# A change to a kernel

A Trainium2 kernel in raw Bass. Each change is traced through the code before it is run; then its result is given, and at the end why.

## The inputs

From the reference program:

~~~python
D_MODEL = 1024
BATCH = 1
SEQ = 512
DEPTH = 1
GDN_HEADS = 4
GDN_HEAD_DIM = 128
GDN_WIDTH = GDN_HEADS * GDN_HEAD_DIM
CONV_WIDTH = 4
CHUNK = 64
SWA_HEADS = 8
SWA_HEAD_DIM = 64
SWA_WIDTH = SWA_HEADS * SWA_HEAD_DIM
DILATED_PATTERNS = ((128, 1), (512, 4), (2048, 16))
NUM_BUCKETS = 32
MAX_DISTANCE = 2048
MIX_WIDTH = GDN_WIDTH + SWA_WIDTH
IN_SIZES = (GDN_WIDTH, GDN_WIDTH, GDN_WIDTH, GDN_WIDTH, GDN_HEADS, GDN_HEADS,
            SWA_WIDTH, SWA_WIDTH, SWA_WIDTH)
IN_COLS = sum(IN_SIZES)
D_FF = ((-(-8 * D_MODEL // 3)) + 255) // 256 * 256
RMS_EPS = 1e-6
DEPTH_2 = 2
GRID_W = 64
CTX_LEN = 256
HEAD_DIM = 64
Q_BLOCK = 128
ROPE_THETA = 10000.0
EPS = 1e-6
MIX_HALF = D_MODEL // 2
NA_HEADS = MIX_HALF // HEAD_DIM
NA_WIN_R = 8
NA_WIN_C = 16
DA_VDIM = 2 * HEAD_DIM
DA_HEADS = MIX_HALF // DA_VDIM
GQA_Q_HEADS = MIX_HALF // HEAD_DIM
GQA_KV_HEADS = GQA_Q_HEADS // 4
HY_WIDTH = MIX_HALF
HY_EMB_DIM = 33
HY_FILTER_ORDER = 64
HY_FAST_DECAY = 0.3
def setup_inputs(seed=0):
    out = dict(first_inputs(seed))
    for name, value in second_inputs(seed + 1).items():
        if name != "x":
            out[name + "_2"] = value
    return out
def setup_inputs(seed=0):
    import zlib
    import numpy as np
    out = dict(_drawn_inputs(seed))
    spreads = {}
    factors = {'ffn_conv_b_2': 7.279,
     'na_q_gain_2': 8.0,
     'na_k_gain_2': 8.0,
     'na_rpb_2': 64.0,
     'da_q_gain_2': 8.0,
     'da_k_gain_2': 8.0,
     'da_lambda_q1_2': 6.789,
     'da_lambda_k1_2': 5.757,
     'da_lambda_q2_2': 8.0,
     'da_lambda_k2_2': 8.0,
     'da_subln_gain_2': 4.798,
     'gqa_q_gain_2': 8.0,
     'gqa_k_gain_2': 8.0,
     'hy_conv_b_2': 4.462,
     'hy_b2_2': 2.732,
     'hy_freq_2': 8.0}
    for name, (base, spread) in spreads.items():
        noise = np.random.default_rng([zlib.crc32(name.encode()), seed]).standard_normal(out[name].shape)
        drawn = base * np.exp(spread * noise) if base else spread * noise
        out[name] = jnp.asarray(drawn.astype(out[name].dtype))
    for name, factor in factors.items():
        out[name] = (out[name] * factor).astype(out[name].dtype)
    return out
~~~

## The kernel

This version passes the check below. Parts that the changes do not touch are left out, as marked.

~~~python
import concourse.bass as bass
import numpy as np
from concourse import mybir
from concourse.alu_op_type import AluOpType as ALU
from contextlib import ExitStack
F32 = mybir.dt.float32
R32 = mybir.dt.float32r
ACT = mybir.ActivationFunctionType
AX = mybir.AxisListType
P = 128
D = 1024
DT = D // P
S = 512
CTX = 256
T = S + CTX
# ... lines 16 to 18 left out
HD = 64
CHUNK = 64
PAIRS = S // P
# ... lines 22 to 24 left out
GRID_W = 64
WIN_R, WIN_C = 8, 16
EMB, ORDER = 33, 64
BUCKETS = 32
MASKED = -1.0e30
# ... lines 30 to 36 left out
SLOTS = 4
SPLITS = 2
CHUNKS = ((0, 6), (6, 8), (14, 8))
FFN_UNITS = 2 * FT + DT * len(CHUNKS)
LINE = 640
# ... lines 42 to 79 left out
FIRST = {}
UNITS = 0
for _name, _n in STREAM:
    FIRST[_name] = UNITS
    UNITS += _n
ADA = 6 * DT
class Serial:
    def __init__(self, eng, own):
        self.eng, self.own, self.n, self.at, self.per = eng, own, 0, None, 0
    def enter(self, at, per):
        self.at, self.per, self.begin = at, per, self.n
# ... lines 91 to 93 left out
        self.at = None
def link(e, ins):
    e.n += 1
    ins.then_inc(e.own, 1)
    e.eng.wait_ge(e.own, e.n if e.at is None else e.at * e.per + (e.n - e.per))
class Core:
    def __init__(self, nc, ctx, dram):
        self.nc, self.ctx, self.dram = nc, ctx, dram
        self.at = nc.sbuf_base + (-nc.sbuf_base) % 32
# ... lines 103 to 108 left out
        self.mix = self.mix_flat.rearrange("p (t n) -> p t n", t=DT)
        self.mix_lo = self.over(mix_at, "mix_lo", DT * T, R32).rearrange("p (t n) -> p t n", t=DT)
        big_at = self.at
        self.big = self.place("big", 16384)
# ... lines 113 to 120 left out
        self.probs = self.place("probs", 2 * T).rearrange("p (s n) -> p s n", s=2)
        self.params = self.place("params", NPARAM)
        self.eps = self.par("eps")
        ada_at = self.at
# ... lines 125 to 127 left out
        levels_at = max(self.at, ada_at + 4 * (5 * D - CCOL["levels"][1]))
        self.at = levels_at + (-levels_at) % 32
# ... lines 130 to 135 stand in the diff
        self.small = self.place("small", 128)
        self.ps = ctx.enter_context(nc.psum_tensor("ps", [P, 8 * 512], F32))
        self.sems = {}
        self.slot_landed = [self.sem(f"slot_landed_{i}") for i in range(SLOTS)]
        self.unit_done = self.sem("unit_done")
# ... lines 141 to 151 left out
    def over(self, at, name, cols, dtype=F32):
        return self.nc.alloc_sbuf_tensor_at(name, [P, cols], dtype, offset=at)[:, :]
# ... lines 154 to 157 left out
    def sem(self, name):
        if name not in self.sems:
            self.sems[name] = self.ctx.enter_context(self.nc.semaphore(name))
        return self.sems[name]
    def bank(self, b, n=512, off=0):
        return self.ps[:, b * 512 + off:b * 512 + off + n]
# ... lines 164 to 173 left out
    def const(self, name, i=0, n=None):
        return self.consts[:, CCOL[name][0] + i:CCOL[name][0] + i + (n or P)]
# ... lines 176 to 178 left out
    def slot_ready(self, eng, u, loop=None):
        more = 0 if loop is None else loop[0] * (16 * loop[1] // SLOTS)
# ... lines 181 to 184 left out
def split_ahead(k, s, upto):
    upto = min(upto, UNITS)
    for u in range(k.u_next, upto):
        k.slot_ready(s.eng, u)
        if u >= SPLITS:
            s.eng.wait_ge(k.unit_done, u - SPLITS + 1)
        s.eng.copy(k.w_hi[:, u % SPLITS, :], k.ring[:, u % SLOTS, :]).then_inc(k.hi_done, 1)
    k.u_next = max(k.u_next, upto)
# ... lines 193 to 196 left out
def unit_products(k, pe, buf, slot, hi, lo, blocks, widths, ready=None):
# ... lines 198 to 207 left out
def dense_tensor(k, pe, name, tiles, hi, lo, widths, evac, ready=None, nbuf=4, behind=None):
# ... lines 209 to 217 left out
    per = D // width
# ... lines 219 to 234 left out
    for _ in range(times):
# ... lines 236 to 238 left out
    return sum(1 if other in GATHERED else DT for other in NORMS[:norms_before(name)])
def gathered_before(name):
    return (DT - 1) * GATHERED.index(name)
def norm_square(k, s, name, t, src, n, sq=None):
# ... lines 243 to 259 left out
        ins = s.eng.activation(k.small[:, 96:96 + n // P], k.bank(6, n // P), ACT.Sqrt, bias=k.eps)
    else:
        ins = s.eng.activation(k.rstd[:, 0:n], k.ps[:, 6 * 512:6 * 512 + n], ACT.Sqrt, bias=k.eps)
# ... lines 263 to 268 left out
    last = pe.matmul(k.bank(6), k.const("ones_d"), sq[:, t % 2, 0:S], start=t == 0, stop=t == DT - 1)
    if n > S:
        last = pe.matmul(k.bank(7, n - S), k.const("ones_d"), sq[:, t % 2, S:n], start=t == 0, stop=t == DT - 1)
# ... lines 272 to 278 left out
        last = pe.matmul(k.bank(6, 1, b), sq[:, 0, b * P:(b + 1) * P], k.const("ones_d")[:, 0:1], start=True, stop=True)
# ... lines 280 to 282 left out
        last = pe.matmul(k.ps[:, 2048 + b * P:2048 + (b + 1) * P], k.small[:, 104 + b:105 + b].broadcast_to([P, P]),
                         k.const("ident"), start=True, stop=True)
# ... lines 285 to 309 left out
    def lower(t):
        v.eng.wait_ge(k.sem("norm_hi"), c0 + t + 1)
        v.eng.tensor_tensor(lo[:, t, 0:n], bufs[t % 3], k.h_hi[:, t, 0:n].bitcast(F32), ALU.subtract)\
            .then_inc(k.sem("norm_lo"), 1)
        v.eng.wait_ge(k.sem("norm_lo"), c0 + t + 1)
# ... lines 315 to 332 left out
    def __init__(self, k, name, tiles, values, units, width, dst, before, rotated_before, jobs):
        self.k, self.name, self.tiles, self.values, self.units = k, name, tiles, values, units
        self.width, self.dst, self.b, self.r, self.jobs = width, dst, before, rotated_before, jobs
        self.evac = k.sem(name + "_evac")
        self.squares, self.summed = k.sem("head_squares"), k.sem("head_summed")
        self.rooted, self.normed = k.sem("head_rooted"), k.sem("head_normed")
        self.swapped, self.rotated = k.sem("head_swapped"), k.sem("head_rotated")
        n, slots = tiles, [[] for _ in range(max(tiles + units, len(jobs)) + 3)]
        rotates = jobs[0][5]
        for i in range(1, n):
            if rotates and i >= 2:
                slots[i].append(("turn", i - 2, 4))
            slots[i].append(("norm", i - 1, None))
        if rotates:
            slots[n] += [("turn", n - 2, 6)]
            slots[n + 1] += [("norm", n - 1, None)]
            slots[n + 2] += [("turn", n - 1, 6)]
        else:
            for j in range(n - 1, len(jobs)):
                slots[n + (j - n + 1) // 2].append(("norm", j, None))
        self.slots = slots
# ... lines 354 to 423 left out
    def vector(self, v):
        k, n = self.k, self.tiles
        for events in self.slots:
            for what, j, bank in events:
                x, _, gain, _, _, _ = self.jobs[j]
                size = x.shape[-1]
                if what == "norm":
                    v.eng.wait_ge(self.rooted, self.b + j + 1)
                    if j < n:
                        v.eng.wait_ge(self.evac, j + 1)
                    link(v, v.eng.reciprocal(k.rstd[:, 0:size], k.probs[:, j % 2, 0:size]))
                    v.eng.scalar_tensor_tensor(x, x, gain, k.rstd[:, 0:size], ALU.mult, ALU.mult).then_inc(self.normed, 1)
                    v.eng.wait_ge(self.normed, self.b + j + 1)
                else:
                    v.eng.wait_ge(self.swapped, self.r + j + 1)
                    link(v, v.eng.tensor_tensor(k.probs_t[:, 0:S], k.bank(bank), k.const("sin", 0, S), ALU.mult))
                    link(v, v.eng.tensor_tensor(x[:, 0:S], x[:, 0:S], k.const("cos", 0, S), ALU.mult))
                    v.eng.tensor_tensor(x[:, 0:S], x[:, 0:S], k.probs_t[:, 0:S], ALU.add).then_inc(self.rotated, 1)
                    v.eng.wait_ge(self.rotated, self.r + j + 1)
        v.eng.wait_ge(k.unit_done, FIRST[self.values] + self.units)
        for b in range(3):
            link(v, v.eng.tensor_copy(self.dst[:, b, :], k.bank(b, self.width)))
class Attention:
    def __init__(self, k, before, products_before, items):
        self.k, self.b, self.items = k, before, items
        self.scores, self.maxed, self.exps = k.sem("att_scores"), k.sem("att_maxed"), k.sem("att_exps")
        self.normed, self.turned, self.copied = k.sem("att_normed"), k.sem("att_turned"), k.sem("att_copied")
        self.summed, self.stored = k.sem("att_summed"), k.sem("att_stored")
        self.m, n = [], products_before
        for it in items:
            self.m.append(n)
            n += not it["open"]
    def tensor(self, pe, bias_loaded=None):
        k, N = self.k, len(self.items)
# ... lines 458 to 490 left out
    def vector(self, v, between=None):
        k, N = self.k, len(self.items)
        for i in range(N + 3):
# ... lines 494 to 501 left out
            if 1 <= i <= N:
# ... lines 503 to 508 left out
                    link(v, v.eng.tensor_tensor(k.small[:, 8 + j:9 + j], k.small[:, 8 + j:9 + j], it["factor"], ALU.mult))
                if it["adds"]:
                    ins = v.eng.scalar_tensor_tensor(pr, pr, k.small[:, 8 + j:9 + j], k.turns[(i - 2) % 3][:, 0:n],
                                                     ALU.mult, ALU.add)
                else:
                    ins = v.eng.tensor_scalar(pr, pr, k.small[:, 8 + j:9 + j], None, ALU.mult)
                ins.then_inc(self.normed, 1)
                v.eng.wait_ge(self.normed, self.b + i)
            if i >= 3 and not self.items[i - 3]["open"]:
                it, m = self.items[i - 3], self.m[i - 3]
                v.eng.wait_ge(self.summed, m + 1)
                v.eng.tensor_copy(it["out"], k.bank(6 + m % 2, P)[it["rows"]]).then_inc(self.stored, 1)
                v.eng.wait_ge(self.stored, m + 1)
    def scalar(self, s):
        k, N = self.k, len(self.items)
        for i in range(N + 2):
            if i >= 2 and not self.items[i - 2]["open"]:
                n = P * len(self.items[i - 2]["values"])
                m = self.m[i - 2]
                s.eng.wait_ge(self.turned, m + 1)
                if m >= self.m[0] + 1:
                    s.eng.wait_ge(self.summed, m)
                s.eng.copy(k.probs_t[:, 0:n], k.ps[:, 2048:2048 + n]).then_inc(self.copied, 1)
            if i < N:
                n = P * len(self.items[i]["values"])
                s.eng.wait_ge(self.maxed, self.b + i + 1)
                if i >= 3:
                    if self.items[i - 3]["open"]:
                        s.eng.wait_ge(self.normed, self.b + i - 1)
                    else:
                        s.eng.wait_ge(self.turned, self.m[i - 3] + 1)
# ... lines 540 to 545 stand in the diff
    def lower(t):
        v.eng.wait_ge(k.sem("norm_hi"), c0 + t + 1)
        v.eng.tensor_tensor(lo[:, t, 0:S], k.sq[:, t % 2, 0:S], k.h_hi[:, t, 0:S].bitcast(F32),
                            ALU.subtract).then_inc(k.sem("norm_lo"), 1)
        v.eng.wait_ge(k.sem("norm_lo"), c0 + t + 1)
# ... lines 551 to 557 left out
def plain_norm_scalar(k, s, name):
    norm_root(k, s, name, S)
    c0 = DT * LOWERED.index(name)
    for t in range(DT):
        s.eng.wait_ge(k.sem("norm_scaled"), c0 + t + 1)
        s.eng.copy(k.h_hi[:, t, 0:S], k.sq[:, t % 2, 0:S]).then_inc(k.sem("norm_hi"), 1)
MIXES = ["mix1", "mix_e", "mix_o"]
def mix_split_scalar(k, s, name, n):
    for t in range(DT):
        s.eng.copy(k.h_hi[:, t, 0:n], k.mix[:, t, 0:n]).then_inc(k.sem("mix_hi"), 1)
def mix_split_vector(k, v, name, n):
    c0 = DT * MIXES.index(name)
    for t in range(DT):
        v.eng.wait_ge(k.sem("mix_hi"), c0 + t + 1)
        v.eng.tensor_tensor(k.mix_lo[:, t, 0:n], k.mix[:, t, 0:n], k.h_hi[:, t, 0:n].bitcast(F32), ALU.subtract)\
            .then_inc(k.sem("mix_lower"), 1)
def post_norm_vector(k, v, name, m, gain):
    rstd = norm_rstd(k, v, name, S)
    for t in range(DT):
# ... lines 577 to 590 stand in the diff
        v.eng.wait_ge(k.unit_done, FIRST[name] + j + 1)
        for q, (a, b) in enumerate(parts):
            base = 1024 * (j % 3)
            ins = v.eng.scalar_tensor_tensor(k.x[:, j, a:b], k.ps[:, base + a:base + b], k.mod[:, layer, 16 + j, q:q + 1],
                                             k.x[:, j, a:b], ALU.mult, ALU.add)
            if q == len(parts) - 1:
                ins.then_inc(evac, 1)
                v.eng.wait_ge(evac, j + 1)
# ... lines 599 to 603 left out
class Ffn:
    def __init__(self, k, name, layer, n, ada, norm, total=None):
        self.k, self.name, self.layer, self.n, self.total = k, name, layer, n, total
        self.parts = ((0, S), (S, n)) if n > S else ((0, S),)
        self.u0, self.ada, self.norm = FIRST[name], ada, norm
        self.lin, self.act, self.taps = k.sem(name + "_lin"), k.sem(name + "_act"), k.sem(name + "_taps")
        self.hidden, self.upper, self.ready = k.sem(name + "_hidden"), k.sem(name + "_upper"), k.sem(name + "_ready")
        self.added = k.sem(name + "_added")
        if layer is not None:
            self.w, self.b = COL[f"ffn_w{layer}"][0], COL[f"ffn_b{layer}"][0]
# ... lines 614 to 617 left out
    def ada_load(self, s, n, it=0):
        if self.ada is None or n >= ADA:
            return
        k, at = self.k, ADA * self.ada + n
# ... lines 622 to 633 left out
    def ada_tile(self, v, n, it=0):
        if self.ada is None:
            return
        k, at = self.k, ADA * self.ada + n
# ... lines 638 to 652 left out
        for scale in (8, 32):
# ... lines 654 to 725 left out
def ffn_vector(f, v):
    k, n = f.k, f.n
    for c, (m0, nm) in enumerate(CHUNKS):
# ... lines 729 to 756 left out
        per = (2 * (2 * len(f.parts) - 1) if f.layer is not None else 0) + (2 if f.ada is not None else 0)
# ... lines 758 to 766 left out
        for j in range(DT):
            buf = 1024 * (j % 3)
            v.eng.wait_ge(k.unit_done, u + 2 * nm + j + 1)
            if f.layer is None:
                if c == 0:
                    ins = v.eng.tensor_copy(f.total[:, j, :], k.bank(2 * (j % 3)))
                else:
                    ins = v.eng.tensor_tensor(f.total[:, j, :], k.bank(2 * (j % 3)), f.total[:, j, :], ALU.add)
            else:
                for q, (a, b) in enumerate(f.parts):
                    ins = v.eng.scalar_tensor_tensor(k.x[:, j, a:b], k.ps[:, buf + a:buf + b],
# ... lines 778 to 805 left out
def attn_views(k):
    return (k.view(k.big, 0, 4, T), k.view(k.big, 4 * T, 4, T), k.view(k.big, 8 * T, 6, HALF))
def dil_views(k):
    return (k.view(k.big, 0, 4, S), k.view(k.big, 2048, 4, S), k.view(k.big, 4096, 4, HALF),
# ... lines 810 to 826 stand in the diff
    bias = k.view(k.big, 12 * T, 8, 14 * GRID_W)
    out = []
    for i in (4, 5, 0, 1, 2, 3):
        for h in range(8):
            r, t = slice(HD * (h % 2), HD * (h % 2) + HD), h // 2
            vals = [val[:, b, t * P:(t + 1) * P] for b in range(6)]
            blk = slice(i * P, (i + 1) * P)
            if i < 4:
                out.append(item(q[r, t, blk], [(key[r, t, 0:S], 0), (key[r, t, S:T], S)],
                                [(k.const("flip"), bias[:, h, (6 - 2 * i) * GRID_W:(6 - 2 * i) * GRID_W + S], 0)],
                                vals, k.mix[r, t, blk], rows=r))
            else:
                out.append(item(q[r, t, blk], [(key[r, t, S:T], 0)], [], vals[4:], k.mix[r, t, blk], rows=r))
    return out
def na_mask_vector(k, v, i):
    if 6 <= i < 14:
        if i == 6:
            v.eng.wait_ge(k.sem("na_bias"), 256)
# ... lines 845 to 876 stand in the diff
                      [(q[:, t, :], k.const("heads64"), k.par("na_q"), "eps_query", float(HD), False) for t in range(4)]
                      + [(key[:, t, :], k.const("heads64"), k.par("na_k"), "eps", 1.0, False) for t in range(4)]
                      + [(k.mix[:, 4 + t, :], k.const("heads128"), k.par("subln"), "eps_subln", SUBLN, False)
                         for t in range(4)])
def diff_project(k):
    q, key, val = attn_views(k)
    return Projection(k, "w_diff_qk", 8, "w_diff_v", 4, HALF, val, 8, 0,
                      [(q[:, t, :], k.const("heads64"), k.par("da_q"), "eps_query", float(HD), True) for t in range(4)]
                      + [(key[:, t, :], k.const("heads64"), k.par("da_k"), "eps", 1.0, True) for t in range(4)])
def gqa_project(k):
    q, key, val = gqa_views(k)
# ... lines 888 to 928 left out
def start_scalar(k, s):
    s.eng.wait_ge(k.loaded, 32)
    s.eng.wait_ge(k.sem("lam_sums"), 1)
    s.eng.activation(k.small[:, 114:116], k.bank(7, 2), ACT.Exp).then_inc(k.sem("lam_exps"), 1)
    s.eng.wait_ge(k.sem("lam_exps"), 1)
def values_vector(k, v, name, units, dst, width, blocks):
    v.eng.wait_ge(k.unit_done, FIRST[name] + units)
    for b in range(blocks):
        link(v, v.eng.tensor_copy(dst[:, b, :], k.bank(b, width)))
def dil_project_tensor(k, pe):
    dense_tensor(k, pe, "w_dil_qk", 8, k.h_hi, k.lo1, (S,), k.sem("dil_project_evac"), (k.sem("norm_lo"), 0))
    pe.wait_ge(k.sem("dil_project_evac"), 8)
    pe.wait_ge(k.sem("dil_tables"), 48)
    hot, rel, logs = k.big[0:BUCKETS, 10240:10240 + LINE], k.big[0:BUCKETS, 10880:10888], k.big[0:1, 10888:10888 + LINE]
    for off, n, b in ((0, 512, 6), (512, LINE - 512, 7)):
        pe.matmul(k.ps[0:8, b * 512:b * 512 + n], rel, hot[:, off:off + n], start=True, stop=False)
        last = pe.matmul(k.ps[0:8, b * 512:b * 512 + n], k.consts[0:1, CCOL["ones"][0]:CCOL["ones"][0] + 8],
                         logs[:, off:off + n], start=False, stop=True)
    last.then_inc(k.sem("dil_lines"), 1)
    for u in range(4):
# ... lines 949 to 961 stand in the diff
    s.eng.wait_ge(k.sem("dil_lines_out"), 16)
    s.eng.dma_start(dil_views(k)[3], bass.AP(k.dram["lines"], 0, [[1, P], [LINE, 8], [1, S]])).then_inc(k.sem("dil_bias"), 16)
def gdn_project_tensor(k, pe):
    slot = FIRST["w_gdn_gates"] % SPLITS
    pe.wait_ge(k.lo_done, FIRST["w_gdn_gates"] + 1)
    for b in range(DT):
        w = slice(b * GATES, (b + 1) * GATES)
        last = products(pe, k.ps[0:GATES, 512:2 * 512], (k.w_hi[:, slot, w], k.w_lo[:, slot, w]),
                        (k.h_hi[:, b, 0:S], k.lo1[:, b, 0:S]), b == 0, b == DT - 1)
    last.then_inc(k.unit_done, 1)
# ... lines 972 to 980 left out
def gdn_project_scalar(k, s):
# ... lines 982 to 991 left out
    def root(j):
# ... lines 993 to 995 left out
        s.eng.activation(k.probs[:, j % 2, 0:S], k.bank(5 + 2 * (j % 2)), ACT.Sqrt, bias=k.par("eps_delta" if j < 4 else "eps"),
                         scale=float(P) if j < 4 else 1.0).then_inc(k.sem("head_rooted"), 1)
    for j in range(16):
# ... lines 999 to 1001 left out
        src = k.bank(2 * (j % 4))
# ... lines 1003 to 1034 left out
    beta, _, soft = gate_rows(k)
# ... lines 1036 to 1041 left out
        link(s, s.eng.activation(soft, soft, ACT.Exp, scale=-1.0))
        s.eng.activation(soft, soft, ACT.Ln, bias=k.par("one")[DECAYS]).then_inc(k.sem("gates_exp"), 1)
# ... lines 1044 to 1071 left out
    beta, y, _ = gate_rows(k)
    if j == 3:
        pe.wait_ge(k.sem("gates_rows"), 1)
        for row, at, bank in ((y, DECAYS, 1), (beta, slice(0, GH), 3)):
# ... lines 1076 to 1086 left out
        for bank, tile, left in ((0, 8 + h, "masks_v_left"), (1, 4 + h, "masks_k_left")):
# ... lines 1088 to 1095 left out
        base = 2 + 3 * (h % 2)
# ... lines 1097 to 1107 left out
        blk = slice(4 * h, 4 * h + 4)
        v.eng.wait_ge(k.sem("masks_exp"), 3 * h + 3)
        link(v, v.eng.tensor_tensor(m["a"][:, blk, :], m["a"][:, blk, :], mats(k.const("later")), ALU.mult))
        link(v, v.eng.tensor_tensor(m["at"][:, blk, :], m["at"][:, blk, :], mats(k.const("upto")), ALU.mult))
    for h in range(GH):
        blk = slice(4 * h, 4 * h + 4)
# ... lines 1114 to 1126 left out
        blk = slice(4 * h, 4 * h + 4)
# ... lines 1128 to 1130 left out
        base = 2 + 3 * (h % 2)
        for dst, b in ((m["a"][:, blk, :], base), (m["at"][:, blk, :], base + 1),
                       (m["egc"][:, h, :].rearrange("p (b n) -> p b n", b=4), base + 2)):
# ... lines 1134 to 1153 left out
        blk = slice(4 * h, 4 * h + 4)
# ... lines 1155 to 1162 left out
    link(v, v.eng.tensor_tensor(dst, all_blocks(k.const("ident")), dst, ALU.subtract))
# ... lines 1164 to 1219 left out
        blk = slice(4 * h, 4 * h + 4)
# ... lines 1221 to 1429 left out
        for n, (table, src) in enumerate((("cos", "z"), ("sin", "z"), ("cos", "even"), ("sin", "odd"))):
# ... lines 1431 to 1457 left out
    for n, (src, table) in enumerate((("yc", "inverse_cos"), ("ys", "inverse_sin"))):
# ... lines 1459 to 1473 left out
def sync_program(k, sp):
    d = k.dram
    for half, landed in enumerate(k.x_loaded):
        tiles = slice(half * DT // 2, (half + 1) * DT // 2)
# ... lines 1478 to 1481 left out
    for name, n in STREAM:
        u0 = FIRST[name]
        def load(a, it=0):
            if u0 + a >= SLOTS:
                sp.wait_ge(k.lo_done, it * SLOTS + (u0 + a - SLOTS + 1))
            sp.dma_start(k.ring[:, (u0 + a) % SLOTS, :], d[name][it * SLOTS + a]).then_inc(k.slot_landed[(u0 + a) % SLOTS], 16)
# ... lines 1488 to 1492 left out
        for a in range(looped * SLOTS, n):
            load(a)
            if u0 + a == SLOTS - 1:
                for dst, src in ((k.consts[:, 0:early], d["consts"][:, 0:early]),
                                 (k.consts[:, late:NCONST], d["consts"][:, late:NCONST]), (k.x[:, :, S:T], d["ctx"])):
                    sp.dma_start(dst, src).then_inc(k.loaded_late, 16)
# ... lines 1499 to 1501 left out
def gpsimd_program(k, pool):
    def lower(a, it=0):
# ... lines 1504 to 1514 stand in the diff
    act.dma_start(k.big[0:BUCKETS, 10880:10888], d["rel_bias"]).then_inc(hot, 16)
    act.dma_start(k.big[0:1, 10888:10888 + LINE], d["log_counts"]).then_inc(hot, 16)
def load_na_bias(k, act):
    bias = k.view(k.big, 12 * T, 8 * 14, GRID_W)
    wide = 2 * GRID_W - 1
# ... lines 1520 to 1524 left out
def load_hyena_net(k, act):
    b, d = hy_views(k), k.dram
    for name, src in (("w1", "hy_w1"), ("w2", "hy_w2"), ("w3", "hy_w3"), ("feats", "feats")):
        act.dma_start(b[name], d[src]).then_inc(k.sem("hy_net_loaded"), 16)
def load_hyena_tables(k, act):
    b, d = hy_views(k), k.dram
    for name, src, landed in (("w4", "hy_w4", "hy_tables"), ("decay", "decay", "hy_tables"),
                              ("cos", "dft_cos", "hy_transforms"), ("sin", "dft_sin", "hy_transforms")):
        act.dma_start(b[name], d[src]).then_inc(k.sem(landed), 16)
def tensor_program(k, pe):
    start_tensor(k, pe)
    k.after(pe, "start")
# ... lines 1537 to 1544 stand in the diff
    k.after(pe, "gdn_project")
    gdn_masks_tensor(k, pe)
# ... lines 1547 to 1562 left out
    ffn_tensor(ffn1(k), pe, norm_lo("norm2"))
# ... lines 1564 to 1581 stand in the diff
    hy_turn_tensor(k, pe)
    k.after(pe, "hy_turn")
# ... lines 1584 to 1592 left out
def scalar_program(k, act):
    s = Serial(act, k.sem("scalar_own"))
    end = lambda stage: stage_end(k, act, k.scalar_stages, stage)
# ... lines 1596 to 1602 left out
    split_ahead(k, s, SPLITS)
    end("start")
    plain_norm_scalar(k, s, "norm1")
# ... lines 1606 to 1612 stand in the diff
    end("gdn_project")
    gdn_masks_scalar(k, s)
# ... lines 1615 to 1638 left out
    end("ffn1_post")
    modulate_scalar(k, s, "mod_a0", 0, 0, T)
# ... lines 1641 to 1652 stand in the diff
    along_scalar(k, s, "w_out_e", k.sem("mix_e_evac"), "mod_f0", k.x, T)
    end("mix_e_out")
# ... lines 1655 to 1658 left out
    modulate_scalar(k, s, "mod_a1", 1, 0, T)
    end("mod_a1")
# ... lines 1661 to 1667 stand in the diff
    load_hyena_tables(k, act)
    hy_turn_scalar(k, s)
# ... lines 1670 to 1684 left out
def vector_program(k, dve):
    v = Serial(dve, k.sem("vector_own"))
    end = lambda stage: stage_end(k, dve, k.vector_stages, stage)
# ... lines 1688 to 1694 left out
    plain_norm_vector(k, v, "norm1", "g_mix_pre", k.lo1)
# ... lines 1696 to 1702 stand in the diff
    end("gdn_project")
# ... lines 1704 to 1728 left out
    modulate_vector(k, v, "mod_a0", k.lo2, T)
# ... lines 1730 to 1740 stand in the diff
    residual_vector(k, v, "w_out_e", 0, T, k.sem("mix_e_evac"), "mod_f0")
# ... lines 1742 to 1746 left out
    modulate_vector(k, v, "mod_a1", k.lo2, T)
# ... lines 1748 to 1754 stand in the diff
    end("hy_turn")
# ... lines 1756 to 1768 left out
    end("ffn3")
# ... lines 1770 to 1775 stand in the diff
            sync_program(k, sp)
        @block.gpsimd
        def _(pool):
            gpsimd_program(k, pool)
        @block.tensor
        def _(pe):
            tensor_program(k, pe)
        @block.scalar
        def _(act):
            scalar_program(k, act)
        @block.vector
        def _(dve):
            vector_program(k, dve)
def constants():
# ... lines 1790 to 1792 left out
    same = i // CHUNK == j // CHUNK
# ... lines 1794 to 1807 left out
    first = np.clip(cq - WIN_C // 2, 0, GRID_W - WIN_C)
    out["na_mask"][:] = np.where((ck >= first) & (ck < first + WIN_C), 0, MASKED)
    t = np.arange(S)
    pairs = HD // 4
# ... lines 1812 to 1837 left out
    tiles = lambda a: np.ascontiguousarray(a.reshape(4, P, -1).transpose(1, 0, 2).astype(f))
# ... lines 1839 to 1841 left out
def by_output(w, blocks=DT):
# ... lines 1843 to 1847 left out
    per = 1024 // n
# ... lines 1849 to 1853 left out
    first, out = alternate(gate, up), []
    for m0, nm in CHUNKS:
        out.append(first[2 * m0:2 * (m0 + nm)])
        rows = np.zeros((DT, P, D), np.float32)
# ... lines 1858 to 1862 left out
def padded(a, first=0):
# ... lines 1864 to 1904 left out
    both = lambda v: np.repeat(cols(v), 2, axis=1)
# ... lines 1906 to 1931 left out
def kernel(**inputs):
# ... lines 1933 to 1940 left out
    dram["lines"] = nc.dram_tensor("bias_lines", (8, LINE), F32)
    dram["out"] = nc.dram_tensor("out_0", (P, DT, S), F32, kind="ExternalOutput").ap()
# ... lines 1943 to 1946 left out
~~~

## The check

Each version is built for the chip and then run in the instruction-level simulator with its race detector on. The run must end, and the outputs must be finite and agree with the reference within bounds. A version can fail by a data race, a semaphore race, a deadlock, NaN or inf, wrong values, a read of memory that it has not written, or a refusal by the build. The simulator fills memory that was never written with NaN and refuses most reads of bytes that still belong to an earlier tile.

## Change 1, to the kernel above

~~~diff
--- before.py
+++ after.py
@@ -130,6 +130,8 @@
         self.turns = [self.probs[:, 0, :], self.probs[:, 1, :],
                       self.over(levels_at - 4 * T, "probs_third", T)]
         self.ada = self.over(ada_at, "ada_place", 5 * D).rearrange("p (s n) -> p s n", s=5)
+        self.pair_probs = [self.probs.rearrange("p s n -> p (s n)"), self.over(ada_at, "pair_probs", 2 * T)]
+        self.pair_turned = self.over(ada_at + 4 * 2 * T, "pair_turned", 4 * T)
         self.consts = self.place("consts", NCONST)
         self.mod_flat = self.place("mod", 2 * 96)
         self.mod = self.mod_flat.rearrange("p (l n s) -> p l n s", l=2, s=2)
@@ -540,6 +542,174 @@
                 s.eng.activation(k.turns[i % 3][:, 0:n], k.ps[:, 1024 * (i % 2):1024 * (i % 2) + n], ACT.Exp,
                                  bias=k.small[:, i % 4:i % 4 + 1],
                                  accum_out=k.small[:, 4 + i % 4:5 + i % 4]).then_inc(self.exps, 1)
+class PairAttention:
+    def __init__(self, k, pairs, width, before=None):
+        self.k, self.pairs, self.width = k, pairs, width
+        self.scores, self.maxed, self.exps = k.sem("pair_scores"), k.sem("pair_maxed"), k.sem("pair_exps")
+        self.inverted, self.scaled, self.mixed = k.sem("pair_inverted"), k.sem("pair_scaled"), k.sem("pair_mixed")
+        self.turned, self.summed, self.stored = k.sem("pair_turned"), k.sem("pair_summed"), k.sem("pair_stored")
+        self.copied = (k.sem("pair_copied_a"), k.sem("pair_copied_b"))
+        self.first = before.last if before is not None else dict(pairs=0, parted=0, scaled=0, mixed=0, chunks=0, copies=(0, 0))
+        self.joined = [sum(it["joined"] for it in pairs[:p]) for p in range(len(pairs))]
+        self.wide = [sum(it["keys"].shape[-1] > S for it in pairs[:p]) for p in range(len(pairs) + 1)]
+        self.parted = k.sem("pair_parted")
+        chunks, copies = self.first["chunks"], list(self.first["copies"])
+        self.chunks, self.use, self.freed, N = {}, {}, [], len(pairs)
+        for p in range(1, N + 2):
+            for h in range(2):
+                if h == 1 and p >= 2:
+                    self.use[(p - 2, 2)] = len(self.freed)
+                    self.freed.append((self.stored, self.nth(p - 1)))
+                if p <= N and (h == 0 or not pairs[p - 1]["joined"]):
+                    self.use[(p - 1, h)], self.chunks[(p - 1, h)] = len(self.freed), []
+                    for b in range(0, pairs[p - 1]["blocks"], 3):
+                        chunks, copies[h] = chunks + 1, copies[h] + 1
+                        self.chunks[(p - 1, h)].append((len(self.freed), b, min(b + 3, pairs[p - 1]["blocks"]), chunks, copies[h]))
+                        self.freed.append((self.copied[h], copies[h]))
+        joined = sum(it["joined"] for it in pairs)
+        self.last = dict(pairs=self.nth(N), parted=self.first["parted"] + self.wide[N], mixed=self.first["mixed"] + joined, chunks=chunks, copies=tuple(copies),
+                         scaled=self.first["scaled"] + 2 * N - joined)
+    def nth(self, p):
+        return self.first["pairs"] + p
+    def score_at(self, p, h):
+        base = 1536 * (p % 2)
+        return base if h == 0 else base + (768 if self.pairs[p]["keys"].shape[-1] > 512 else 512)
+    def probs(self, p, h):
+        return self.k.pair_probs[p % 2][:, h * self.width:h * self.width + self.pairs[p]["keys"].shape[-1]]
+    def probs_turned(self, p, h, a, b):
+        at = (2 * (p % 2) + h) * self.width
+        return self.k.pair_turned[:, at + a * P:at + b * P]
+    def small(self, p, first, h):
+        at = first + 2 * (p % 2) + h
+        return self.k.small[:, at:at + 1]
+    def turn_bank(self, use):
+        return 6 + use % 2
+    def reuse(self, pe, use):
+        if use >= 2:
+            pe.wait_ge(*self.freed[use - 2])
+    def score(self, pe, p):
+        k, it = self.k, self.pairs[p]
+        n = it["keys"].shape[-1]
+        if p >= 2:
+            if self.pairs[p - 2]["bias"] is None:
+                pe.wait_ge(self.exps, 2 * self.nth(p - 1))
+            else:
+                pe.wait_ge(self.maxed, 2 * self.nth(p - 1))
+        def piece(h, a, b):
+            r, at = slice(HD * h, HD * h + HD), self.score_at(p, h)
+            return pe.matmul(k.ps[:, at + a:at + b], it["q"][r], it["keys"][r, a:b], start=True, stop=True)
+        if n <= S:
+            piece(0, 0, n)
+            last = piece(1, 0, n)
+        else:
+            piece(0, 0, S)
+            piece(1, 0, n - S).then_inc(self.parted, 1)
+            piece(1, n - S, n)
+            pe.wait_ge(self.parted, self.first["parted"] + self.wide[p] + 1)
+            last = piece(0, S, n)
+        last.then_inc(self.scores, 1)
+    def turn(self, pe, p, h):
+        k, it = self.k, self.pairs[p]
+        if it["joined"]:
+            pe.wait_ge(self.mixed, self.first["mixed"] + self.joined[p] + 1)
+        else:
+            pe.wait_ge(self.scaled, self.first["scaled"] + 2 * p - self.joined[p] + h + 1)
+        for use, a, b, _, _ in self.chunks[(p, h)]:
+            self.reuse(pe, use)
+            src = self.probs(p, 1 if it["joined"] else h)
+            for i in range(a, b):
+                last = pe.transpose(k.bank(self.turn_bank(use), P, (i - a) * P), src[:, i * P:(i + 1) * P], k.const("ident"))
+            last.then_inc(self.turned, 1)
+    def sum(self, pe, p):
+        k, it, use = self.k, self.pairs[p], self.use[(p, 2)]
+        for h in range(1 if it["joined"] else 2):
+            pe.wait_ge(self.copied[h], self.chunks[(p, h)][-1][4])
+        self.reuse(pe, use)
+        out, n = self.turn_bank(use) * 512, it["blocks"]
+        for b, val in enumerate(it["values"]):
+            if it["joined"]:
+                last = pe.matmul(k.ps[:, out:out + P], val, self.probs_turned(p, 0, b, b + 1), start=b == 0, stop=b == n - 1)
+            else:
+                for h in range(2):
+                    r = slice(HD * h, HD * h + HD)
+                    last = pe.matmul(k.ps[r, out:out + P], val[:, r], self.probs_turned(p, h, b, b + 1), start=b == 0,
+                                     stop=b == n - 1)
+        last.then_inc(self.summed, 1)
+    def tensor(self, pe):
+        N = len(self.pairs)
+        for p in range(N + 2):
+            if p < N:
+                self.score(pe, p)
+            if 1 <= p <= N:
+                self.turn(pe, p - 1, 0)
+            if p >= 2:
+                self.sum(pe, p - 2)
+            if 1 <= p <= N and not self.pairs[p - 1]["joined"]:
+                self.turn(pe, p - 1, 1)
+    def scalar(self, s):
+        k, N = self.k, len(self.pairs)
+        for p in range(N + 1):
+            if p >= 1:
+                for use, a, b, turned, _ in self.chunks[(p - 1, 0)]:
+                    s.eng.wait_ge(self.turned, turned)
+                    s.eng.copy(self.probs_turned(p - 1, 0, a, b), k.bank(self.turn_bank(use), (b - a) * P))\
+                        .then_inc(self.copied[0], 1)
+            if p < N:
+                it, n = self.pairs[p], self.pairs[p]["keys"].shape[-1]
+                for h in range(2):
+                    s.eng.wait_ge(self.maxed, 2 * self.nth(p) + (2 if it["bias"] is None else h + 1))
+                    at = self.score_at(p, h)
+                    src, sign = (k.ps[:, at:at + n], 1.0) if it["bias"] is None else (self.probs(p, h), -1.0)
+                    s.eng.activation(self.probs(p, h), src, ACT.Exp, bias=self.small(p, 0, h), scale=sign,
+                                     accum_out=self.small(p, 4, h)).then_inc(self.exps, 1)
+    def vector(self, v):
+        k, N = self.k, len(self.pairs)
+        def invert(p, h):
+            it = self.pairs[p]
+            v.eng.wait_ge(self.exps, 2 * self.nth(p) + h + 1)
+            if it["joined"] and h == 1:
+                link(v, v.eng.reciprocal(self.small(p, 8, h), self.small(p, 4, h)))
+                ins = v.eng.tensor_tensor(self.small(p, 8, h), self.small(p, 8, h), it["factor"], ALU.mult)
+            else:
+                ins = v.eng.reciprocal(self.small(p, 8, h), self.small(p, 4, h))
+            ins.then_inc(self.inverted, 1)
+        for p in range(N + 2):
+            if p < N:
+                it, n = self.pairs[p], self.pairs[p]["keys"].shape[-1]
+                v.eng.wait_ge(self.scores, self.nth(p) + 1)
+                for h in range(2):
+                    at = self.score_at(p, h)
+                    if it["bias"] is None:
+                        ins = v.eng.tensor_reduce(self.small(p, 0, h), k.ps[:, at:at + n], AX.X, ALU.max, negate=True)
+                    else:
+                        ins = v.eng.tensor_tensor_reduce(self.probs(p, h), k.ps[:, at:at + n], it["bias"][h], 1.0, -MASKED,
+                                                         ALU.add, ALU.min, self.small(p, 0, h))
+                    ins.then_inc(self.maxed, 1)
+            if p >= 2:
+                v.eng.wait_ge(self.summed, self.nth(p - 2) + 1)
+                v.eng.tensor_copy(self.pairs[p - 2]["out"], k.bank(self.turn_bank(self.use[(p - 2, 2)]), P))\
+                    .then_inc(self.stored, 1)
+            if p < N:
+                invert(p, 0)
+            if 1 <= p <= N and not self.pairs[p - 1]["joined"]:
+                for use, a, b, turned, _ in self.chunks[(p - 1, 1)]:
+                    v.eng.wait_ge(self.turned, turned)
+                    v.eng.tensor_copy(self.probs_turned(p - 1, 1, a, b), k.bank(self.turn_bank(use), (b - a) * P))\
+                        .then_inc(self.copied[1], 1)
+            if p < N:
+                invert(p, 1)
+                if self.pairs[p]["joined"]:
+                    v.eng.wait_ge(self.inverted, 2 * self.nth(p) + 2)
+                    v.eng.wait_ge(self.scaled, self.first["scaled"] + 2 * p - self.joined[p] + 1)
+                    v.eng.scalar_tensor_tensor(self.probs(p, 1), self.probs(p, 1), self.small(p, 8, 1), self.probs(p, 0),
+                                               ALU.mult, ALU.add).then_inc(self.mixed, 1)
+        v.eng.wait_ge(self.stored, self.nth(N))
+    def gpsimd(self, pool):
+        for p, it in enumerate(self.pairs):
+            for h in range(1 if it["joined"] else 2):
+                pool.wait_ge(self.inverted, 2 * self.nth(p) + h + 1)
+                pool.tensor_scalar(self.probs(p, h), self.probs(p, h), self.small(p, 8, h), 1.0, ALU.mult, ALU.mult)\
+                    .then_inc(self.scaled, 1)
 def plain_norm_vector(k, v, name, gain, lo):
     rstd = norm_rstd(k, v, name, S)
     c0 = DT * LOWERED.index(name)
@@ -577,14 +747,6 @@
         link(v, v.eng.scalar_tensor_tensor(m[:, t, 0:S], m[:, t, 0:S], k.par(gain, t), rstd,
                                           ALU.mult, ALU.mult))
         v.eng.tensor_tensor(k.x[:, t, 0:S], k.x[:, t, 0:S], m[:, t, 0:S], ALU.add).then_inc(k.sem("x_updated"), 1)
-def copy_out_scalar(k, s, name, tiles, dst, width, evac, scale=None):
-    for j in range(tiles):
-        s.eng.wait_ge(k.unit_done, FIRST[name] + j + 1)
-        split_ahead(k, s, FIRST[name] + j + 1 + SPLITS)
-        w = width(j)
-        src = k.ps[:, 1024 * (j % 4):1024 * (j % 4) + w]
-        s.eng.activation(dst(j), src, ACT.Copy, scale=1.0 if scale is None else scale(j)).then_inc(evac, 1)
-        s.eng.wait_ge(evac, j + 1)
 def residual_vector(k, v, name, layer, n, evac, norm):
     parts = ((0, S), (S, n)) if n > S else ((0, S),)
     for j in range(DT):
@@ -810,17 +972,18 @@
             k.view(k.big, 6144, 8, S))
 def item(q, keys, bias, values, out, rows=slice(0, P), factor=None, adds=False, is_open=False):
     return dict(q=q, keys=keys, bias=bias, values=values, out=out, rows=rows, factor=factor, adds=adds, open=is_open)
-def dil_items(k):
+def pair(q, keys, values, out, bias=None, factor=None):
+    return dict(q=q, keys=keys, values=values, blocks=len(values), out=out, bias=bias, factor=factor,
+                joined=factor is not None)
+def dil_pairs(k):
     q, key, val, bias = dil_views(k)
     out = []
-    for h in range(8):
-        r, t = slice(HD * (h % 2), HD * (h % 2) + HD), h // 2
+    for t in range(4):
         for i in range(4):
             n = (i + 1) * P
             blk = slice(i * P, n)
-            out.append(item(q[r, t, blk], [(key[r, t, 0:n], 0)],
-                            [(k.const("flip"), bias[:, h, S - n:S], 0)],
-                            [val[:, b, t * P:(t + 1) * P] for b in range(i + 1)], k.mix[r, 4 + t, blk], rows=r))
+            out.append(pair(q[:, t, blk], key[:, t, 0:n], [val[:, b, t * P:(t + 1) * P] for b in range(i + 1)],
+                            k.mix[:, 4 + t, blk][:, ::-1], bias=[bias[:, 2 * t + h, S - n:S] for h in range(2)]))
     return out
 def na_items(k):
     q, key, val = attn_views(k)
@@ -845,32 +1008,26 @@
         bias = k.view(k.big, 12 * T + (i - 6) * 14 * GRID_W, 14, GRID_W)
         v.eng.tensor_tensor(bias, bias, k.const("na_mask", 0, GRID_W).unsqueeze(1).broadcast_to([P, 14, GRID_W]),
                             ALU.add).then_inc(k.sem("na_masked"), 1)
-def diff_items(k):
+def diff_pairs(k):
     q, key, val = attn_views(k)
     out = []
     for t in range(4):
         vals = [val[:, b, t * P:(t + 1) * P] for b in range(6)]
         for i in range(6):
             blk = slice(i * P, (i + 1) * P)
-            for sub in range(2):
-                r = slice(HD * sub, HD * sub + HD)
-                keys = [(key[r, t, 0:S], 0), (key[r, t, S:T], S)] if i < 4 else [(key[r, t, S:T], 0)]
-                out.append(item(q[r, t, blk], keys, [], vals if i < 4 else vals[4:], k.mix[:, 4 + t, blk],
-                                factor=k.small[:, 116:117] if sub else None, adds=sub == 1, is_open=sub == 0))
+            out.append(pair(q[:, t, blk], key[:, t, 0:T] if i < 4 else key[:, t, S:T], vals if i < 4 else vals[4:],
+                            k.mix[:, 4 + t, blk], factor=k.small[:, 116:117]))
     return out
 def gqa_views(k):
     return k.view(k.big, 0, 4, T), k.view(k.big, 4 * T, 1, T), k.view(k.big, 5 * T, 6, P)
-def gqa_items(k):
+def gqa_pairs(k):
     q, key, val = gqa_views(k)
-    out = []
-    for t in range(4):
-        for e in range(2):
-            r = slice(HD * e, HD * e + HD)
-            for i in range(4):
-                blk = slice(i * P, (i + 1) * P)
-                out.append(item(q[r, t, blk], [(key[r, 0, 0:S], 0), (key[r, 0, S:T], S)], [],
-                                [val[:, b, :] for b in range(6)], k.mix[r, t, blk], rows=r))
-    return out
+    return [pair(q[:, t, i * P:(i + 1) * P], key[:, 0, 0:T], [val[:, b, :] for b in range(6)],
+                 k.mix[:, t, i * P:(i + 1) * P]) for t in range(4) for i in range(4)]
+def pair_stages(k):
+    dil = PairAttention(k, dil_pairs(k), S)
+    diff = PairAttention(k, diff_pairs(k), T, dil)
+    return dict(dil=dil, diff=diff, gqa=PairAttention(k, gqa_pairs(k), T, diff))
 def na_project(k):
     q, key, val = attn_views(k)
     return Projection(k, "w_na_qk", 8, "w_na_v", 4, HALF, val, 16, 8,
@@ -949,13 +1106,23 @@
         values_unit(k, pe, "w_dil_v", k.lo1, 4, HALF, u)
 def dil_project_vector(k, v):
     v.eng.wait_ge(k.sem("dil_lines"), 1)
-    v.eng.tensor_copy(k.big[0:8, 11528:11528 + LINE], k.ps[0:8, 6 * 512:6 * 512 + LINE]).then_inc(k.sem("dil_lines_kept"), 1)
+    v.eng.tensor_scalar(k.big[0:8, 11528:11528 + LINE], k.ps[0:8, 6 * 512:6 * 512 + LINE], -1.0, None, ALU.mult)\
+        .then_inc(k.sem("dil_lines_kept"), 1)
     v.eng.wait_ge(k.sem("dil_lines_kept"), 1)
     values_vector(k, v, "w_dil_v", 4, dil_views(k)[2], HALF, 4)
 def dil_project_scalar(k, s):
     q, key, _, _ = dil_views(k)
-    copy_out_scalar(k, s, "w_dil_qk", 8, lambda j: (q if j < 4 else key)[:, j % 4, :], lambda j: S,
-                    k.sem("dil_project_evac"), lambda j: HD ** -0.5 if j < 4 else 1.0)
+    evac = k.sem("dil_project_evac")
+    for j in range(8):
+        s.eng.wait_ge(k.unit_done, FIRST["w_dil_qk"] + j + 1)
+        split_ahead(k, s, FIRST["w_dil_qk"] + j + 1 + SPLITS)
+        src = k.bank(2 * (j % 4))
+        if j < 4:
+            s.eng.activation(q[:, j, :].rearrange("p (b n) -> p b n", b=4)[:, :, ::-1], src.rearrange("p (b n) -> p b n", b=4),
+                             ACT.Copy, scale=-HD ** -0.5).then_inc(evac, 1)
+        else:
+            s.eng.copy(key[:, j - 4, :], src).then_inc(evac, 1)
+        s.eng.wait_ge(evac, j + 1)
     s.eng.wait_ge(k.sem("dil_lines_kept"), 1)
     s.eng.dma_start(k.dram["lines"].ap(), k.big[0:8, 11528:11528 + LINE]).then_inc(k.sem("dil_lines_out"), 16)
     split_ahead(k, s, FIRST["w_dil_v"] + 4 + SPLITS)
@@ -1504,11 +1671,21 @@
         pool.wait_ge(k.hi_done, it * SLOTS + (a + 1))
         pool.tensor_tensor(k.w_lo[:, a % SPLITS, :], k.ring[:, a % SLOTS, :], k.w_hi[:, a % SPLITS, :].bitcast(F32),
                            ALU.subtract).then_inc(k.lo_done, 1)
-    with pool.Fori(0, UNITS // SLOTS) as it:
-        for a in range(SLOTS):
-            lower(a, it)
-    for a in range(UNITS // SLOTS * SLOTS, UNITS):
-        lower(a)
+    def lower_units(first, end):
+        loops = (end - first) // SLOTS
+        if loops >= 2:
+            with pool.Fori(0, loops) as it:
+                for a in range(SLOTS):
+                    lower(first + a, it)
+            first += loops * SLOTS
+        for a in range(first, end):
+            lower(a)
+    done = 0
+    for stage, values, units in (("dil", "w_dil_v", 4), ("diff", "w_diff_v", 4), ("gqa", "w_gqa_v", 1)):
+        lower_units(done, FIRST[values] + units + SPLITS)
+        done = FIRST[values] + units + SPLITS
+        k.pairs[stage].gpsimd(pool)
+    lower_units(done, UNITS)
 def load_distance_tables(k, act):
     hot, d = k.sem("dil_tables"), k.dram
     act.dma_start(k.big[0:BUCKETS, 10240:10240 + LINE], d["buckets"]).then_inc(hot, 16)
@@ -1537,8 +1714,7 @@
     norm_gathered_sum(k, pe, "norm1", S)
     dil_project_tensor(k, pe)
     k.after(pe, "dil_project")
-    pe.wait_ge(k.sem("dil_bias"), 16)
-    Attention(k, 0, 0, dil_items(k)).tensor(pe)
+    k.pairs["dil"].tensor(pe)
     k.after(pe, "dil_attend")
     pe.wait_ge(k.loaded_late, 48)
     gdn_project_tensor(k, pe)
@@ -1564,18 +1740,18 @@
     norm_tensor(k, pe, "mod_a0", T)
     diff_project(k).tensor(pe, k.lo2, norm_lo("mod_a0"))
     k.after(pe, "diff_project")
-    Attention(k, 32, 32, diff_items(k)).tensor(pe)
+    k.pairs["diff"].tensor(pe)
     k.after(pe, "diff_attend")
     na_project(k).tensor(pe, k.lo2)
     k.after(pe, "na_project")
-    Attention(k, 80, 56, na_items(k)).tensor(pe, (k.sem("na_masked"), 8))
+    Attention(k, 0, 0, na_items(k)).tensor(pe, (k.sem("na_masked"), 8))
     k.after(pe, "na_attend")
     dense_tensor(k, pe, "w_out_e", DT, k.h_hi, k.mix_lo, (S, CTX), k.sem("mix_e_evac"), mix_lower("mix_e"), nbuf=3)
     norm_gathered_sum(k, pe, "mod_f0", T)
     ffn_tensor(Ffn(k, "w_ffn2", 0, T, 1, "mod_a1"), pe, norm_lo("mod_f0"))
     gqa_project(k).tensor(pe, k.lo2, norm_lo("mod_a1"))
     k.after(pe, "gqa_project")
-    Attention(k, 128, 104, gqa_items(k)).tensor(pe)
+    k.pairs["gqa"].tensor(pe)
     k.after(pe, "gqa_attend")
     dense_tensor(k, pe, "w_hy", 12, k.h_hi, k.lo2, (S,), k.sem("hy_taps_done"), behind=lambda j: hy_net_tensor(k, pe, j))
     k.after(pe, "hy_project")
@@ -1606,7 +1782,7 @@
     end("norm1")
     dil_project_scalar(k, s)
     end("dil_project")
-    Attention(k, 0, 0, dil_items(k)).scalar(s)
+    k.pairs["dil"].scalar(s)
     end("dil_attend")
     act.wait_ge(k.loaded_late, 48)
     gdn_project_scalar(k, s)
@@ -1641,12 +1817,12 @@
     end("mod_a0")
     diff_project(k).scalar(s)
     end("diff_project")
-    Attention(k, 32, 32, diff_items(k)).scalar(s)
+    k.pairs["diff"].scalar(s)
     end("diff_attend")
     na_project(k).scalar(s)
     end("na_project")
     load_na_bias(k, act)
-    Attention(k, 80, 56, na_items(k)).scalar(s)
+    Attention(k, 0, 0, na_items(k)).scalar(s)
     end("na_attend")
     mix_split_scalar(k, s, "mix_e", T)
     end("mix_e_split")
@@ -1661,7 +1837,7 @@
     gqa_project(k).scalar(s)
     end("gqa_project")
     load_hyena_net(k, act)
-    Attention(k, 128, 104, gqa_items(k)).scalar(s)
+    k.pairs["gqa"].scalar(s)
     end("gqa_attend")
     hy_project_scalar(k, s)
     end("hy_project")
@@ -1696,7 +1872,8 @@
     end("norm1")
     dil_project_vector(k, v)
     end("dil_project")
-    Attention(k, 0, 0, dil_items(k)).vector(v)
+    dve.wait_ge(k.sem("dil_bias"), 16)
+    k.pairs["dil"].vector(v)
     end("dil_attend")
     dve.wait_ge(k.loaded_late, 48)
     gdn_project_vector(k, v)
@@ -1730,11 +1907,11 @@
     end("mod_a0")
     diff_project(k).vector(v)
     end("diff_project")
-    Attention(k, 32, 32, diff_items(k)).vector(v)
+    k.pairs["diff"].vector(v)
     end("diff_attend")
     na_project(k).vector(v)
     end("na_project")
-    Attention(k, 80, 56, na_items(k)).vector(v, lambda i: na_mask_vector(k, v, i))
+    Attention(k, 0, 0, na_items(k)).vector(v, lambda i: na_mask_vector(k, v, i))
     end("na_attend")
     mix_split_vector(k, v, "mix_e", T)
     end("mix_e_split")
@@ -1748,7 +1925,7 @@
     end("mod_a1")
     gqa_project(k).vector(v)
     end("gqa_project")
-    Attention(k, 128, 104, gqa_items(k)).vector(v)
+    k.pairs["gqa"].vector(v)
     end("gqa_attend")
     hy_project_vector(k, v)
     end("hy_project")
@@ -1770,6 +1947,7 @@
 def build(nc, dram):
     with ExitStack() as ctx:
         k = Core(nc, ctx, dram)
+        k.pairs = pair_stages(k)
         block = ctx.enter_context(nc.Block())
         @block.sync
         def _(sp):
~~~

### Trace

1. Hunks in order.
- `Core`: `pair_probs[0]` is `probs` flattened; `pair_probs[1]` (1536 words) and `pair_turned` (3072 words) overlay `ada_at`.
- `PairAttention`: twelve `pair_*` semaphores; scores in banks 0–5, transposes and sums in banks 6–7; `small[:, 0:12]`; a GpSimd part.
- `copy_out_scalar` removed.
- `dil_pairs`, `diff_pairs`, `gqa_pairs`, `pair_stages` replace three item lists.
- `dil_project_*`: bias lines negated; `q` negated and reversed per 128-block.
- `gpsimd_program`: lowering cut into four runs around three attentions.
- Engine programs: new calls, `dil_bias` wait moved from TensorE to VectorE, remaining `Attention` counters start at `0, 0`.
- `build`: `k.pairs` created.

2. Overlay extent, in words from `ada_at`. For dil (`width` 512) the top is 1536 + 4·512 = 3584. For diff only h = 0 is written: 1536 + 3·768 = 3840. For gqa it is 4608, inside the 5120 words that `ada` already covers. Dil runs before the GDN stage, so 3584 must stay below `levels_at`; lines 125–127 and `CCOL["levels"]` are left out. Every read of `probs(p, h)` and `probs_turned` follows a write of the same columns under the same name in the same pair.

3. Score layout. Narrow pairs: p = 0 uses banks 0 and 1, p = 1 starts at 1536, banks 3 and 4. Wide pairs (n = 768), base 0: `piece(0,0,512)` bank 0; `piece(1,0,256)` columns 768–1023, bank 1; `piece(1,256,768)` bank 2; `piece(0,512,768)` columns 512–767, bank 1. No matmul crosses a bank. Do two row tiles meet in bank 1? The Trainium skill, "PSUM — Partial Sum Buffer", says different row tiles must be synchronised on one bank. `pe.wait_ge(self.parted, first + wide[p] + 1)` stands between them: value 1 at diff p = 0, 16 at the last wide diff pair, 17 to 32 in gqa. Each piece is a single `start=True` matmul, so cleared bits cost nothing.

4. Two readers on score banks. Without bias ScalarE waits `maxed` ≥ 2·nth(p)+2, after both VectorE reductions. With bias ScalarE reads SBUF only, after `maxed` ≥ 2·nth(p)+h+1. TensorE rewrites the banks at p after 2·nth(p−1): dil p = 2 waits `maxed` 2, gqa p = 2 (first 40) waits `exps` 82, the count after pair 1·0 of that stage, 2·40+2. That matches the last reader in both forms.

5. Reuse of `probs`. Pair p overwrites the buffer that `turn(p-2, h)` reads. Both turns of p−2 are issued in TensorE trip p−1, before `score(p)`. The Trainium skill, "TensorE: Matmul & The Clock Gate", states that matmuls finish in program order and that a transpose is a matmul, so `scores` ≥ nth(p)+1 covers them. ScalarE's write follows through `maxed`. The GpSimd scaling and the `mixed` instruction of p−2 were waited by those turns. `probs_turned(p)` is last read by `sum(p-2)` in trip p, before `turn(p)` in trip p+1, whose `turned` count gates the copy.

6. Columns of `small`. Column group 0 of pair p−2 is read by Exp; `invert(p-2, h)` waits `exps` before VectorE reaches p. Group 4 is read by the reciprocal and group 8 by GpSimd or the `mixed` instruction; all precede `scaled`/`mixed`, then turn, `scores(p)`, `maxed(p)`. Same-engine read-after-write on VectorE: `link` after the joined reciprocal, and `wait_ge(self.inverted, 2*nth(p)+2)` before `scalar_tensor_tensor`. Both hazards carry a semaphore.

7. Banks 6–7. The constructor numbers uses in TensorE's order: turn(p−1,0), sum(p−2), turn(p−1,1). Dil start: use 0 turn(0,0) bank 6; use 1 turn(0,1) bank 7; use 2 turn(1,0) waits `copied_a` 1; use 3 sum(0) waits `copied_b` 1; use 4 turn(1,1) waits `copied_a` 2; use 5 waits `stored` 1. Pair 3 has four blocks, chunks 0–3 and 3–4, at most 384 columns. Every use has one reader and `freed[use-2]` names it, so two engines never share a bank.

8. Deadlock in a middle gqa trip, uses A0, A1, Sum, B0, B1. A0 and A1 wait VectorE copies of trip p−1. Sum waits A0's copy, first in ScalarE trip p. B0 waits A1's copy. B1 waits `stored` of p−2, issued in VectorE trip p ahead of `invert(p,0)` and the B copies. `invert(p,0)` needs Exp, which follows only A copies and `maxed`. turn(p−1,1) needs `inverted` from the end of VectorE trip p−1. No cycle forms. The last trip N+1 holds only `sum(N-1)` and its store.

9. Counts. Each semaphore has one incrementing engine. `inverted`, `maxed`, `exps` rise by two per pair: 32, 80, 112. `scaled`: dil 32; diff waits 32+p+1, ending at 56 = 32 + 48 − 24; gqa ends at 88. `mixed` ends at 24. `Attention` now has one user, so zero offsets agree.

10. GpSimd split. `lower(first + a, it)` waits `hi_done` ≥ 4·it+first+a+1; slots modulo 4 and 2 are unaffected by 4·it. Before dil it lowers to `FIRST["w_dil_v"] + 6`, which `split_ahead(k, s, FIRST["w_dil_v"] + 4 + SPLITS)` supplies. For diff and gqa the matching call sits in `Projection.scalar`, left out. Its `tensor_scalar` is SBUF-only and in place, each partition reading itself.

11. Accumulation in `sum`. Two groups open in one bank, partitions 0–63 and 64–127, both `start=b == 0`. The PSUM page of the Trainium skill states groups in different quadrants of a bank are independent. `val[:, r]` gives 64 columns for 64 output partitions.

12. Values for dil. `bias[p, h, j] = lines[h, p + j]` was row-flipped by `flip`. Now partition p holds query 127−p, which wants the unflipped row p, and `[:, ::-1]` restores the order on output. With `q` and lines negated the sum is −(score+bias), its minimum is −max, and Exp with scale −1 gives exp(score+bias−max). Masked entries become +1e30 and give 0. The argument order and operator pair of `tensor_tensor_reduce`, and reversed slices in the builder, are not printed; the Trainium skill does not say. It has one PSUM input. Diff gives probs1·inv1·factor + probs0·inv0, as before.

13. Removed waits. `dil_bias` ≥ 16 now guards VectorE, the only reader of the bias. The inlined copy loop keeps the `unit_done` and `evac` waits; `bank(2*(j%4))` equals the old offset.

14. Weighing. No printed line yields a fault. The riskiest new access is the second row tile's write into shared bank 1 or 4, closed by the `parted` wait. Remaining doubt lies in unseen matters: builder acceptance of step 12's forms and twelve more semaphores, then the split count of step 10, then the overlay bound of step 2. The version is expected to pass.

Verdict before the run: it passes the check (chance of passing: 66 in 100).

### Result

The version passed the check. It also gave the right result on a Trainium2 chip.

## Why change 1 passed

A near version failed with a data race:

~~~text
PsumBankConflict: PSUM bank conflict (core 0): PE WRITE(ps) and the earlier PE WRITE(ps) both use PSUM bank 1, partitions 0-31, and nothing orders them: the earlier instruction is PE instruction #3865 and engine PE is only synchronized with PE instructions through #3863. PSUM collision: two Tensor Engine matmuls from different row tiles (stationary operands at SBUF partitions 64 and 0, tiling mode 64x128) write the same PSUM bank quadrant (partitions 0-127 and 0-127) without ordering. The PE array runs different row tiles of one tiling mode concurrently; on trn2 this is NRT error 1004 (PSUM_COLLISION) at 4 or more fp32 columns per matmul and silently wrong sums at 1-2 columns.
[cut]
~~~

From that version to this one:

~~~diff
--- before.py
+++ after.py
@@ -550,6 +550,8 @@
         self.turned, self.summed, self.stored = k.sem("pair_turned"), k.sem("pair_summed"), k.sem("pair_stored")
         self.copied = (k.sem("pair_copied_a"), k.sem("pair_copied_b"))
-        self.first = before.last if before is not None else dict(pairs=0, scaled=0, mixed=0, chunks=0, copies=(0, 0))
+        self.first = before.last if before is not None else dict(pairs=0, parted=0, scaled=0, mixed=0, chunks=0, copies=(0, 0))
         self.joined = [sum(it["joined"] for it in pairs[:p]) for p in range(len(pairs))]
+        self.wide = [sum(it["keys"].shape[-1] > S for it in pairs[:p]) for p in range(len(pairs) + 1)]
+        self.parted = k.sem("pair_parted")
         chunks, copies = self.first["chunks"], list(self.first["copies"])
         self.chunks, self.use, self.freed, N = {}, {}, [], len(pairs)
@@ -566,5 +568,5 @@
                         self.freed.append((self.copied[h], copies[h]))
         joined = sum(it["joined"] for it in pairs)
-        self.last = dict(pairs=self.nth(N), mixed=self.first["mixed"] + joined, chunks=chunks, copies=tuple(copies),
+        self.last = dict(pairs=self.nth(N), parted=self.first["parted"] + self.wide[N], mixed=self.first["mixed"] + joined, chunks=chunks, copies=tuple(copies),
                          scaled=self.first["scaled"] + 2 * N - joined)
     def nth(self, p):
@@ -594,8 +596,16 @@
             else:
                 pe.wait_ge(self.maxed, 2 * self.nth(p - 1))
-        pieces = [(0, 0, n), (1, 0, n)] if n <= 512 else [(0, 0, 512), (1, 0, n - 512), (1, n - 512, n), (0, 512, n)]
-        for h, a, b in pieces:
+        def piece(h, a, b):
             r, at = slice(HD * h, HD * h + HD), self.score_at(p, h)
-            last = pe.matmul(k.ps[:, at + a:at + b], it["q"][r], it["keys"][r, a:b], start=True, stop=True)
+            return pe.matmul(k.ps[:, at + a:at + b], it["q"][r], it["keys"][r, a:b], start=True, stop=True)
+        if n <= S:
+            piece(0, 0, n)
+            last = piece(1, 0, n)
+        else:
+            piece(0, 0, S)
+            piece(1, 0, n - S).then_inc(self.parted, 1)
+            piece(1, n - S, n)
+            pe.wait_ge(self.parted, self.first["parted"] + self.wide[p] + 1)
+            last = piece(0, S, n)
         last.then_inc(self.scores, 1)
     def turn(self, pe, p, h):
~~~

The weakest place is `score` for pairs with 768 keys. Head 1 starts at `base + 768`, so at base 0 `piece(1, 0, n - S)` writes columns 768–1023 and `piece(0, S, n)` writes 512–767, both in bank 1 (bank 4 at base 1536). Their stationary operands are `it["q"][r]` at partitions 64 and 0, so they are different row tiles.

The deciding rule comes from the Trainium skill, "PSUM — Partial Sum Buffer": different row tiles may not write one bank at the same time, software must synchronise them, and disjoint columns do not help. The message states the same rule.

The near version issued the four pieces back to back, with only `last.then_inc(self.scores, 1)`. The message names bank 1, operands at partitions 64 and 0, and an earlier instruction #3865 beyond the synchronised #3863. The earlier write is likely `(1, 0, n - 512)` and the later `(0, 512, n)`, in the first wide diff pair. Program order did not separate them, because row tiles overlap in the array.

This version puts `.then_inc(self.parted, 1)` on the first write and `pe.wait_ge(self.parted, self.first["parted"] + self.wide[p] + 1)` before the second. The values are 1–16 in diff and 17–32 in gqa, carried across stages by `self.last`. The near version on a chip: not run.

The trace in hindsight. Step 3 decided it: it placed both row tiles in bank 1 and closed the hazard with the `parted` wait, values 1–16 and 17–32. 

Several steps rested on left-out lines: step 2 (`levels_at` against 3584 words), step 10 (the split count in `Projection.scalar`) and step 12 (the masked value in `log_counts`).

The pass, with the right result on the chip, settles the doubts listed in step 14: the builder accepts the reversed slices and twelve semaphores, the splits suffice, and the overlay harms nothing live.

To carry over. When score matmuls of two heads with operands at different start partitions are packed into PSUM, work out the bank of every piece. Where two row tiles of one tiling mode write the same PSUM bank quadrant, check for a TensorE wait that covers the first matmul, or an explicit drain, before the second; here it is an increment on the first matmul and a wait before the second.
